# Modulated transformer block with four feed-forward layers and two attention mixers

A Trainium2 kernel in Tile, and a series of changes to it. Each change is traced through the code, then its result is given.

The 256 tokens lie in two token tiles of 128 rows in `h`. The normalised, transposed activations are kept as a high and a low part in `nTh` and `nTl`, and weights stream through `rawp` into split pieces, so that `mm3` forms each product from three matmuls accumulated in a PSUM bank. Python generators such as `late`, `hb[0]`, `b0` and `a0` are stepped by `run`, and some are finished by `drain`, which interleaves normalisation, attention and weight preparation with the matmuls. The order in which these statements are issued decides which write a read sees; the framework records each access and makes the engines wait accordingly. Pools with fixed `bufs` per tag bound how many tiles of one tag are live.

## The inputs

The reference program's inputs, by name, type and shape:

~~~text
x: float32 [1, 256, 1024]
c: float32 [1, 1024]
w_ada: float32 [1, 1024, 9216]
b_ada: float32 [1, 9216]
g_pre: float32 [1, 3, 1024]
g_post: float32 [1, 3, 1024]
w_ffn_gate: float32 [1, 2, 1024, 2816]
w_ffn_up: float32 [1, 2, 1024, 2816]
w_ffn_down: float32 [1, 2, 2816, 1024]
w_in: float32 [1, 1024, 3656]
g_kidx: float32 [1, 64]
rel_bias: float32 [32, 8]
g_out_a: float32 [1, 512]
g_out_b: float32 [1, 512]
w_out: float32 [1, 1024, 1024]
c_2: float32 [1, 1024]
positions_2: int32 [1, 256]
ada_w_2: float32 [1, 1024, 9216]
ada_b_2: float32 [1, 9216]
ffn1_norm_2: float32 [1, 1024]
ffn1_w_gate_2: float32 [1, 1024, 2816]
ffn1_w_up_2: float32 [1, 1024, 2816]
ffn1_w_down_2: float32 [1, 2816, 1024]
mix_norm_2: float32 [1, 1024]
w_in_2: float32 [1, 1024, 3232]
q_norm_2: float32 [1, 384]
w_q_up_2: float32 [1, 384, 768]
kv_norm_2: float32 [1, 256]
w_kv_up_2: float32 [1, 256, 1024]
w_fourier_out_2: float32 [1, 512, 1024]
w_mla_out_2: float32 [1, 512, 1024]
w_out_2: float32 [1, 1024, 1024]
ffn2_norm_2: float32 [1, 1024]
ffn2_w_gate_2: float32 [1, 1024, 2816]
ffn2_w_up_2: float32 [1, 1024, 2816]
ffn2_w_down_2: float32 [1, 2816, 1024]
final_norm_2: float32 [1024]
~~~

## The kernel

This version passes the check below. Parts that the changes do not touch are left out, as marked.

~~~python
import math
from contextlib import ExitStack
import numpy as np
import concourse.bass as bass
import concourse.bass_isa as bass_isa
import concourse.tile as tile
from concourse import mybir
from concourse._compat import with_exitstack
F32 = mybir.dt.float32
F32R = mybir.dt.float32r
I32 = mybir.dt.int32
AF = mybir.ActivationFunctionType
OP = mybir.AluOpType
AX = mybir.AxisListType
D = 1024
S = 256
DFF = 2816
NB = DFF // 256
EPS = 1e-6
BIG = 1.0e30
LOW = -3.0e38
TAKEN = -3.3e38
PIECES = 10
AHEAD = 3
MORE = 3
RAWS = 6
class Piece:
    def __init__(self, chunk, lo, n):
        self.chunk, self.lo, self.n = chunk, lo, n
        self.left = chunk.users
        self.h = self.l = None
class Chunk:
    def __init__(self, srcs, a, n, per, users):
        self.srcs, self.a, self.n, self.users = srcs, a, n, users
        self.raw = None
        self.pieces = [Piece(self, i, min(per, a - i)) for i in range(0, a, per)]
        self.steps = len(self.pieces)
class AdaChunk:
    def __init__(self, src, vec, k0):
        self.srcs, self.a, self.n = [(src, 0, 1024)], 1, 1024
        self.vec, self.k0 = vec, k0
        self.raw = None
        self.steps = 1
class FirstAda:
    def __init__(self, srcs, vecs, cg, k0):
        self.srcs, self.a, self.n = srcs, 2, 512
        self.vecs, self.cg, self.k0 = vecs, cg, k0
        self.raw = None
        self.steps = 1
class Vec:
    def __init__(self, p, blk, col, kind, g=None, factor=1.0, first=False):
        self.p = p
        self.blk, self.col, self.kind, self.g, self.factor, self.first = blk, col, kind, g, factor, first
        self.acc = None
        self.nxt = None
        self.ready = False
@with_exitstack
def body(ctx: ExitStack, tc: tile.TileContext, I, K, out, upto=99):
    nc = tc.nc
    PE, ACT, DVE, POOL = nc.tensor, nc.scalar, nc.vector, nc.gpsimd
    cnt = [0]
    def T(pool, shape, dt, tag):
        cnt[0] += 1
        return pool.tile(shape, dt, tag=tag, name=f"{tag}_{cnt[0]}")
    const = ctx.enter_context(tc.tile_pool(name="const", bufs=1))
    rawp = ctx.enter_context(tc.tile_pool(name="rawp", bufs=RAWS))
    wp = ctx.enter_context(tc.tile_pool(name="wp", bufs=PIECES))
    accp = ctx.enter_context(tc.tile_pool(name="accp", bufs=2))
    modp = ctx.enter_context(tc.tile_pool(name="modp", bufs=1))
    nrm = ctx.enter_context(tc.tile_pool(name="nrm", bufs=2))
    ps = ctx.enter_context(tc.tile_pool(name="ps", bufs=2, space=bass.MemoryType.PSUM))
    dram = ctx.enter_context(tc.tile_pool(name="dram", bufs=1, space=bass.MemoryType.DRAM))
    def bank(tag):
        cnt[0] += 1
        return ps.tile([128, 512], F32, tag=tag, name=f"{tag}_{cnt[0]}", bufs=4 if tag == "acc" else 2)
    ctx.enter_context(tc.manual_schedule())
    h = const.tile([128, 2, D], F32, name="h")
    nTh = const.tile([128, 2, 8, 128], F32R, name="nTh")
    nTl = const.tile([128, 2, 8, 128], F32R, name="nTl")
    ident = const.tile([128, 128], F32, name="ident")
    mhalf = const.tile([128, 1], F32, name="mhalf")
    cvec = const.tile([128, 2, 8], F32, name="cvec")
    gcol = const.tile([128, 6, 8], F32, name="gcol")
    ones = const.tile([128, 1], F32, name="ones")
    cosb = const.tile([128, 2, 16], F32, name="cosb")
    sinb = const.tile([128, 2, 16], F32, name="sinb")
    def rows(ap, k0, a, c0, n):
        return ap[k0 * 128:(k0 + a) * 128, c0:c0 + n].rearrange("(k p) c -> p k c", p=128)
    W = {}
    def gu_chunks(key, b, g, u):
        cs = [Chunk([(rows(g, k0, 2, b * 256, 256), 0, 256), (rows(u, k0, 2, b * 256, 256), 256, 256)],
                    2, 512, 2, 2) for k0 in (0, 2, 4, 6)]
        W[key, "gu", b] = [p for c in cs for p in c.pieces]
        return cs
    def mat_chunks(key, ap, kt, c0, n, users, k00=0):
        step = max(1, 1024 // n)
        per = max(1, 1024 // n)
        cs = []
        for k0 in range(0, kt, step):
            a = min(step, kt - k0)
            cs.append(Chunk([(rows(ap, k00 + k0, a, c0, n), 0, n)], a, n, per, users))
        W[key] = [p for c in cs for p in c.pieces]
        return cs
# ... lines 104 to 114 left out
        def group(cg):
            cs = []
            for k0 in (0, 2, 4, 6):
                src = [(rows(ada[0], k0, 2, v.col * 1024 + cg * 256, 256), o, 256) for v, o in ((S0, 0), (A0, 256))]
                cs.append(FirstAda(src, (S0, A0), cg, k0))
            return cs
# ... lines 121 to 144 left out
    def ada_chunks(v):
        return [AdaChunk(rows(ada[v.blk], k, 1, v.col * 1024, 1024), v, k) for k in range(8)]
# ... lines 147 to 168 left out
    def spread(ws, as_, start, by):
        out, done = [], 0
        for i, c in enumerate(ws):
            out.append(c)
            want = max(0, min(len(as_), int(((i + 1) / len(ws) - start) / (by - start) * len(as_))))
            while done < want:
                out.append(as_[done])
                done += 1
        return out
# ... lines 178 to 184 left out
    def load_more():
        while st["load"] < len(loads):
# ... lines 187 to 190 left out
            elif st["more"] < MORE and more and st["load"] < first_loads:
                c.pool = "more"
                cnt[0] += 1
                c.raw = more[0].tile([128, 1024], F32, tag="more", name=f"more_{cnt[0]}", bufs=MORE)
# ... lines 195 to 203 left out
    def finished(c):
        c.todo -= 1
        if c.todo == 0:
            st[c.pool] -= 1
            load_more()
# ... lines 209 to 212 left out
    def vec_init(v):
        settle()
        v.acc = T(accp, [128, 1024], F32, "acc")
        POOL.memset(v.acc, 0.0)
        (POOL if v.first else nc.sync).dma_start(v.acc[0:1, :], adb[v.blk][:, v.col * 1024:(v.col + 1) * 1024])
    mod = {}
    def vec_finish(v):
        def reduce(q):
# ... lines 221 to 224 left out
            if q == 3 and v.kind == "G":
                mod["G"] = v.m
                if v.g is not None:
                    nc.sync.dma_start(v.acc, v.g.partition_broadcast(128))
        def scale(q):
            m = v.m[:, q * 256:(q + 1) * 256]
            POOL.tensor_scalar(m, m, v.factor, 1.0, op0=OP.mult, op1=OP.mult)
            if v.g is not None:
                POOL.tensor_tensor(m, m, v.acc[:, q * 256:(q + 1) * 256], op=OP.mult)
        def column():
            cnt[0] += 1
            c = modp.tile([128, 8], F32, tag="col" + v.kind, name=f"col_{cnt[0]}", bufs=2)
# ... lines 237 to 242 left out
        def by_matmul():
            cnt[0] += 1
            c = modp.tile([128, 8], F32, tag="col" + v.kind, name=f"col_{cnt[0]}", bufs=2)
# ... lines 246 to 251 left out
            else:
                ACT.activation(c, p[:, 0:8], AF.Copy)
        v.ready = True
        if v.kind != "G" and phase[0] in (1, 4):
            jobs.extend([lambda: None] * 4 + [by_matmul])
            return
        for q in range(4):
            jobs.append(lambda q=q: reduce(q))
        if v.kind == "G":
            for q in range(4):
                jobs.append(lambda q=q: scale(q))
        else:
            jobs.append(column)
    def settle(n=99):
        while n > 0 and jobs:
            jobs.pop(0)()
            n -= 1
    def step(eng=None):
# ... lines 270 to 277 left out
        elif isinstance(c, AdaChunk):
# ... lines 279 to 281 left out
            DVE.scalar_tensor_tensor(v.acc, c.view[:, i, :], cvec[:, v.blk, k:k + 1], v.acc,
                                     op0=OP.mult, op1=OP.add)
            if k == 4 and v.nxt is not None and v.nxt.acc is None:
                vec_init(v.nxt)
            if k == 7:
                vec_finish(v)
            r = 0
        else:
# ... lines 290 to 294 left out
            ACT.activation(hi, src, AF.Copy)
            if eng is None and share[0]:
                share[1] = (share[1] + 1) % share[0]
                eng = POOL if share[1] == 0 else DVE
# ... lines 299 to 305 left out
    def blocked():
        if st["item"] >= len(items):
            return True
        c, i = items[st["item"]]
        return isinstance(c, Chunk) and st["live"] >= PIECES
    def tick(n=1, eng=None):
        while n > 0 and not blocked():
            n -= step(eng)
        if calm[0]:
            settle(1)
    phase = [0]
    def close():
        calm[0] = False
        for v in phase_vecs[phase[0]]:
            while not vecs[v].ready:
                assert not blocked(), "modulation waits for room"
                step()
        settle()
        phase[0] += 1
    def need(p, eng=None):
        while p.h is None:
            assert not blocked(), "weights wait for room"
            step(eng)
    def done(p):
        p.left -= 1
        if p.left == 0:
            st["live"] -= 1
    def mm3(o, ah, al, bh, bl, first, last):
        PE.matmul(o, ah, bh, start=first, stop=False)
        PE.matmul(o, al, bh, start=False, stop=False)
        PE.matmul(o, ah, bl, start=False, stop=last)
    def run(gen, n):
        for _ in range(n):
            if next(gen, "end") == "end":
                return False
        return True
    def every(gen, *ns):
        for n in ns:
            run(gen, n)
            yield
    def drain(gen):
        for _ in gen:
            pass
    def rstd_of(ssum, add):
        v = T(nrm, [128, 1], F32, "ms")
        r = T(nrm, [128, 1], F32, "rs")
        POOL.tensor_scalar(v, ssum[:, 0:1], ssum[:, 1:2], add, op0=OP.add, op1=OP.add)
        POOL.tensor_tensor(r, v, mhalf, op=OP.pow)
        return r
    def squares(src, ssum, c, n=512):
        cnt[0] += 1
        junk = nrm.tile([128, 512], F32, tag="junk", name=f"junk_{cnt[0]}", bufs=1)
        ACT.activation(junk[:, :n], src, AF.Square, accum_out=ssum[:, c:c + 1])
    rst = {}
    def stats(t):
        ssum = T(nrm, [128, 2], F32, "ss")
        for c in range(2):
            squares(h[:, t, c * 512:(c + 1) * 512], ssum, c)
        rst[t] = rstd_of(ssum, 1024 * EPS)
    def update(t, accs, post):
        G = mod["G"]
# ... lines 367 to 401 left out
    def affine(t, q, src):
        n = T(nrm, [128, 256], F32, "nq")
        p = phase[0]
        if p in pend:
            pend.pop(p)()
        for i in range(2):
            k = 2 * q + i
# ... lines 409 to 414 left out
    def split_T(hi, lo, pt, n):
        src = pt[:, :n].rearrange("p (a b) -> p a b", b=128)
        ACT.activation(hi, src, AF.Copy)
        DVE.tensor_tensor(lo, src, hi.bitcast(F32), op=OP.subtract)
    def ffn(key, post, late, ahead=lambda: modulated(0)):
        with tc.tile_pool(name=key, bufs=2) as fp:
# ... lines 421 to 441 left out
            def up1(b, t=1):
                hh = T(fp, [128, 256], F32, f"hh{t}")
                DVE.tensor_tensor(hh, hts[t, b], gus[t, b][:, 256:512], op=OP.mult)
                hts[t, b] = hh
            def tr(t, b):
# ... lines 447 to 451 left out
                hi = fp.tile([128, 2, 128], F32R, tag=f"hth{t}", name=f"hth{cnt[0]}", bufs=3)
                lo = fp.tile([128, 2, 128], F32R, tag=f"htl{t}", name=f"htl{cnt[0]}", bufs=3)
                split_T(hi, lo, pt, 256)
                hts[t, b] = hi, lo
            def dn(t, b, tk=True, part=(0, 2)):
                if b == 0 and part[0] == 0:
                    acc[t] = [bank("acc"), bank("acc")]
                hi, lo = hts[t, b]
                for kk in range(*part):
                    p = W[key, "d", b][kk]
                    need(p)
                    for c in range(2):
                        cs = slice(c * 512, (c + 1) * 512)
                        mm3(acc[t][c], hi[:, kk, :], lo[:, kk, :], p.h[:, 0, cs], p.l[:, 0, cs],
                            b == 0 and kk == 0, b == NB - 1 and kk == 1)
                    done(p)
                if tk:
                    tick()
            if late is None:
                opening(gu, tr, dn)
            else:
                run(late, 1)
                gu(0, 0, 0, 2), gu(0, 0, 2, 4, False)
                tick(2, POOL)
                run(late, 1)
                gu(0, 1, 0, 2, False), tr(0, 0)
                run(late, 1)
                tick(1)
                run(late, 1)
                gu(0, 1, 2, 4, False)
                dn(0, 0, False, (0, 1))
                run(late, 1)
                dn(0, 0, False, (1, 2))
                drain(late)
                gu(1, 0, 0, 2), tr(0, 1), gu(1, 0, 2, 4), dn(0, 1)
                gu(1, 1, 0, 2), tr(1, 0), gu(1, 1, 2, 4), dn(1, 0)
            for b in range(AHEAD if late is None else 2, NB - 1):
                calm[0] = b < NB - 2
                if late is None and b == AHEAD + 3:
                    drain(an)
                if late is None and b == AHEAD:
                    an = angles()
                    run(an, 1)
# ... lines 495 to 509 left out
            dn(1, b - 1, False, (1, 2))
            if ahead is not None:
                m0 = ahead()
                run(m0, 1)
# ... lines 514 to 527 left out
    POOL.memset(ident, 0.0)
    POOL.affine_select(out=ident, in_=ident, compare_op=OP.not_equal, fill=1.0, base=0,
                       pattern=[[-1, 128]], channel_multiplier=1)
    POOL.memset(mhalf, -0.5)
# ... lines 532 to 538 left out
    def opening(gu, tr, dn):
        with tc.tile_pool(name="start", bufs=1) as sp:
            more.append(sp)
            load_more()
            for t in range(2):
# ... lines 544 to 556 left out
            def columns(cg):
# ... lines 558 to 568 left out
                n = sp.tile([128, 2, 256], F32, tag="n", name=f"n_{cnt[0]}", bufs=2)
# ... lines 570 to 577 left out
            def low(cg, n):
                for e in range(2):
                    k = 2 * cg + e
                    DVE.tensor_tensor(nTl[:, :, k, :], n[:, e, :].rearrange("p (t q) -> p t q", t=2),
                                      nTh[:, :, k, :].bitcast(F32), op=OP.subtract)
            def upto_ada(cg):
                while isinstance(items[st["item"]][0], FirstAda) and items[st["item"]][0].cg <= cg:
                    step()
            upto_ada(0)
            step()
            n = columns(0)
            for cg in range(4):
# ... lines 590 to 592 left out
                for b in range(AHEAD):
                    need(W["f0", "gu", b][cg], POOL if b else None)
                    if cg == 3:
                        need(W["f0", "gu", AHEAD - 1][cg])
                        need(W["f0", "d", 0][0] if b < 2 else W["f0", "d", 0][1])
                    if b == AHEAD - 1 and cg < 3:
                        upto_ada(cg + 1)
                        need(W["f0", "gu", 0][cg + 1])
# ... lines 601 to 608 left out
    def angles():
        with tc.tile_pool(name="angles", bufs=1) as sp:
# ... lines 611 to 644 left out
    def between(acc, post):
        yield from update(1, acc, post)
        yield from modulated(1)
    def leave():
        for t in range(2):
            nc.sync.dma_start(out[t * 128:(t + 1) * 128, :], h[:, t, :])
    acc = ffn("f0", True, None)
    if upto == 1:
        drain(update(1, acc, True))
        leave()
        return
    late = between(acc, True)
    def unit(t, key, n, o, aside=None):
        k = 0
        for p in W[key]:
            need(p)
            for kk in range(p.n):
                mm3(o, nTh[:, t, k, :], nTl[:, t, k, :], p.h[:, kk, :], p.l[:, kk, :], k == 0, k == 7)
                k += 1
                if k % 4 == 0 and n > 256:
                    tick()
            done(p)
            if aside is not None:
                run(aside, 1)
        tick()
    def stationary(key, dst, scale):
# ... lines 671 to 690 left out
    def out_part(t, accs, key, oh, ol, first, last):
        n = len(W[key])
        for k, p in enumerate(W[key]):
            need(p)
            for c in range(2):
                cs = slice(c * 512, (c + 1) * 512)
                mm3(accs[c], oh(t, k), ol(t, k), p.h[:, 0, cs], p.l[:, 0, cs], first and k == 0, last and k == n - 1)
            done(p)
            if k % 2:
                tick()
            yield
    def mix1(late):
        with tc.tile_pool(name="m4", bufs=8) as m4, tc.tile_pool(name="m1", bufs=1) as m1, \
                tc.tile_pool(name="m2", bufs=4) as m2:
# ... lines 705 to 711 left out
            nc.sync.dma_start(gk, I["g_kidx"].partition_broadcast(128))
            va, vb = big([128, 2, 512]), big([128, 2, 512])
            def head(i):
                return 2 * (i % 4) + i // 4
            def place(i):
                return slice((i // 4) * 64, (i // 4) * 64 + 64), i % 4
            tri = T(m1, [128, 128], F32, "tri")
            nones = T(m1, [128, 128], F32, "nones")
            POOL.memset(nones, -1.0)
            POOL.affine_select(out=tri, in_=nones, compare_op=OP.is_ge, fill=0.0, base=0,
                               pattern=[[-1, 128]], channel_multiplier=1)
            after32 = tmp(128)
            POOL.memset(after32, 0.0)
            POOL.affine_select(out=after32, in_=after32, compare_op=OP.is_ge, fill=-float(2 ** 100), base=-1,
                               pattern=[[1, 128]], channel_multiplier=-1)
            after = T(m1, [128, 128], F32R, "after")
# ... lines 728 to 731 left out
            POOL.memset(causal, 0.0)
            POOL.affine_select(out=causal, in_=causal, compare_op=OP.is_ge, fill=LOW, base=128,
                               pattern=[[-1, 256]], channel_multiplier=1)
            kiT = T(m1, [128, 256], F32, "kiT")
            wi = T(m1, [128, 2, 8], F32, "wi")
            def proj_v(t, key, dst, aside=None):
                o = bank("gu")
                unit(t, key, 512, o, aside)
                ACT.activation(dst[:, t, :], o, AF.Copy)
            def proj_ki(t):
                o = bank("gu")
                unit(t, "kiwi", 72, o[:, :72])
                ssum = T(nrm, [128, 2], F32, "ss")
                squares(o[:, 0:64], ssum, 0, 64)
# ... lines 746 to 754 left out
            def ki_T(t, kin):
                pt = bank("tr")
                PE.transpose(pt[:, :128], kin, ident)
                ACT.activation(kiT[:, t * 128:(t + 1) * 128], pt[:, :128], AF.Copy)
            run(late, 1)
            proj_v(0, "va", va, every(late, 1, 0, 1, 1))
            proj_v(0, "vb", vb, every(late, 1, 0, 0, 9))
            kin0 = proj_ki(0)
            drain(late)
            ACT.preload_act_table_set("natural_log_exp_and_others")
            proj_v(1, "va", va), proj_v(1, "vb", vb)
            kin1 = proj_ki(1)
            calm[0] = True
# ... lines 768 to 777 left out
            bdr = dram.tile([8, 128, 384], F32, name="bdr")
# ... lines 779 to 781 left out
            sc = {0: T(m1, [128, 128], F32, "sc0"), 1: T(m1, [128, 256], F32, "sc1")}
            for t, nh in ((1, 2), (0, 4)):
                w = 512 // nh
                for h0 in range(0, 8, nh):
                    o = bank("acc")
                    for e in range(nh):
                        pr, ct = place(h0 + e)
                        PE.matmul(o[:, e * w:(e + 1) * w], qiT[pr, ct, t * 128:(t + 1) * 128], kiT[pr, 0:w],
                                  start=True, stop=True)
                    rl = tmp(512)
                    ACT.activation(rl, o, AF.Relu)
                    for e in range(nh):
                        DVE.scalar_tensor_tensor(sc[t], rl[:, e * w:(e + 1) * w], wi[:, t, head(h0 + e):head(h0 + e) + 1],
                                                 sc[t] if h0 + e else causal[:, 256 - w:256], op0=OP.mult, op1=OP.add)
                    run(qb, 1)
            keep = {t: T(m1, [128, 128 + 128 * t], F32R, f"keep{t}") for t in range(2)}
# ... lines 798 to 809 left out
            def load_bias():
                q = len(bias)
                bias.append(big([128, 4, 256]))
                nc.sync.dma_start(bias[q], bass.AP(tensor=bdr.tensor, offset=bdr.offset + 127 + q * 128 * 384,
                                                ap=[[383, 128], [2 * 128 * 384, 4], [1, 256]]))
# ... lines 815 to 822 left out
            def filler():
                for _ in qa:
                    yield
                    run(ch[1], 1)
                for _ in ka:
                    yield
                    run(ch[0], 1)
                    run(ch[1], 1)
            fl = filler()
            def sb_z(g):
# ... lines 833 to 843 left out
                L = tmp(768)
# ... lines 845 to 861 left out
            def sb_o(g, zB, aT):
                for e in range(2):
# ... lines 864 to 868 left out
                    PE.matmul(o1, aT[:, 512 + e * 128:512 + e * 128 + 128], vb[:, 1, hs], start=False, stop=True)
                h0 = head(2 * g)
                DVE.tensor_copy(ob.rearrange("p t (h d) -> p t h d", d=64)[:, :, h0:h0 + 3:2, :],
                                zB[:, 256:512].rearrange("p (t e d) -> p t e d", t=2, e=2))
            def head_norm(t, o, gi, k0):
                ssum = T(nrm, [128, 2], F32, "ss")
                squares(o[:, t, :], ssum, 0)
                v = T(nrm, [128, 1], F32, "ms")
                r = T(nrm, [128, 1], F32, "rs")
                DVE.tensor_scalar(v, ssum[:, 0:1], 1.0 / 512, EPS, op0=OP.mult, op1=OP.add)
                POOL.tensor_tensor(r, v, mhalf, op=OP.pow)
                on = T(nrm, [128, 512], F32, "u")
                DVE.scalar_tensor_tensor(on, o[:, t, :], r, gob[:, gi, :], op0=OP.mult, op1=OP.mult)
                yield
                pt = bank("tr")
                for i in range(4):
                    PE.transpose(pt[:, i * 128:(i + 1) * 128], on[:, i * 128:(i + 1) * 128], ident)
                split_T(nTh[:, t, k0:k0 + 4, :], nTl[:, t, k0:k0 + 4, :], pt, 512)
                yield
            def logits(t, h0):
                nh = 4 - 2 * t
                w = 128 * (t + 1)
                o = bank("gu")
                for e in range(nh):
                    pr, ct = place(h0 + e)
                    PE.matmul(o[:, e * w:(e + 1) * w], qaT[pr, ct, t * 128:(t + 1) * 128], kaT[pr, ct, 0:w],
                              start=e == 0, stop=False, skip_group_check=True)
                PE.matmul(o.rearrange("p (e s) -> p e s", s=w), identr, keep[t].unsqueeze(1).to_broadcast([128, nh, w]),
                          start=False, stop=True, skip_group_check=True)
                lg = tmp(512)
                lg3 = lg.rearrange("p (e s) -> p e s", s=w)
                DVE.tensor_tensor(lg3, o.rearrange("p (e s) -> p e s", s=w),
                                  bias[h0 // 4][:, h0 % 4:h0 % 4 + nh, 256 - w:256], op=OP.add)
                nm = T(m2, [128, 4], F32, "nm")
                DVE.tensor_reduce(nm[:, :nh], lg3, op=OP.max, axis=AX.X, negate=True)
                for e in range(nh):
                    ACT.activation(lg3[:, e, :], lg3[:, e, :], AF.Exp, bias=nm[:, e:e + 1],
                                   accum_out=den[t][:, head(h0 + e):head(h0 + e) + 1])
                return lg
            def weigh(t, h0, p, o, v):
                nh = 4 - 2 * t
                pt = bank("tr")
                for i in range(4):
                    PE.transpose(pt[:, i * 128:(i + 1) * 128], p[:, i * 128:(i + 1) * 128], ident)
                pT = tmp(512)
                ACT.activation(pT, pt, AF.Copy)
                yield
                for e in range(nh):
                    hs = slice(head(h0 + e) * 64, head(h0 + e) * 64 + 64)
                    for s in range(t + 1):
                        i = e * (t + 1) + s
                        PE.matmul(o[:, hs], pT[:, i * 128:(i + 1) * 128], v[:, s, hs], start=s == 0, stop=s == t)
                yield
            den = {t: T(m1, [128, 8], F32, f"den{t}") for t in range(2)}
            rec = {t: T(m1, [128, 8], F32, f"rec{t}") for t in range(2)}
            seq = [(0, 0), (0, 4), (1, 0), (1, 2), (1, 4), (1, 6)]
            z = {0: sb_z(0)}
            run(fl, 1)
            z[1] = sb_z(1)
            a = {}
            for g in range(4):
                run(fl, 1)
                a[g] = sb_a(g, *z[g])
                if g < 3:
                    run(fl, 1)
                else:
                    drain(fl)
                    lgs = {seq[0]: logits(*seq[0])}
                sb_o(g, z[g][1], a[g])
                if g + 2 < 4:
                    z[g + 2] = sb_z(g + 2)
                if g == 1:
                    load_bias()
                    gob = big([128, 2, 512])
                    for i, nme in enumerate(("g_out_a", "g_out_b")):
                        nc.sync.dma_start(gob[:, i, :], I[nme].partition_broadcast(128))
            share[0] = 0
            close()
            hb = [head_norm(t, ob, 1, 4) for t in range(2)]
            run(hb[0], 1)
            run(hb[1], 1)
            oa = big([128, 2, 512])
            acc0 = [bank("acc"), bank("acc")]
            b0 = out_part(0, acc0, "wob", lambda t, k: nTh[:, t, 4 + k, :], lambda t, k: nTl[:, t, 4 + k, :], True, False)
            ops = {}
            run(hb[0], 1)
            run(hb[1], 1)
            prev = None
            ha = None
            def finish(t):
                DVE.reciprocal(rec[t], den[t])
                DVE.tensor_tensor(oa[:, t, :].rearrange("p (h d) -> p h d", d=64), ops[t].rearrange("p (h d) -> p h d", d=64),
                                  rec[t].unsqueeze(2).to_broadcast([128, 8, 64]), op=OP.mult)
                return head_norm(t, oa, 0, 0)
            norms = {}
            a0 = out_part(0, acc0, "woa", lambda t, k: nTh[:, t, k, :], lambda t, k: nTl[:, t, k, :], False, True)
            for i, (t, h0) in enumerate(seq):
                if i + 1 < len(seq):
                    lgs[seq[i + 1]] = logits(*seq[i + 1])
                if i != 2:
                    run(b0, 1)
                if h0 == 0:
                    ops[t] = bank("acc")
                wg = weigh(t, h0, lgs.pop((t, h0)), ops[t], va)
                run(wg, 1)
                if prev is not None:
                    drain(prev)
                    if i == 2:
                        norms[0] = finish(0)
                        run(norms[0], 1)
                if i == 4:
                    drain(norms[0])
                prev = wg
                tick()
            run(a0, 1)
            drain(prev)
            norms[1] = finish(1)
            run(norms[1], 1)
            drain(a0)
            fin0 = update(0, acc0, True)
            drain(norms[1])
            acc1 = [bank("acc"), bank("acc")]
            p1 = out_part(1, acc1, "wob", lambda t, k: nTh[:, t, 4 + k, :], lambda t, k: nTl[:, t, 4 + k, :], True, False)
            while run(p1, 1):
                run(fin0, 1)
            drain(fin0)
            p1 = out_part(1, acc1, "woa", lambda t, k: nTh[:, t, k, :], lambda t, k: nTl[:, t, k, :], False, True)
            run(p1, 2)
            m0 = modulated(0)
            run(m0, 1)
            run(p1, 1)
            drain(m0)
            drain(p1)
            return acc1
    acc = mix1(late)
    if upto == 2:
        drain(update(1, acc, True))
        leave()
        return
    late = between(acc, True)
    acc = ffn("f1", True, late)
    if upto == 3:
        drain(update(1, acc, True))
        leave()
        return
    late = between(acc, True)
    acc = ffn("f2", False, late)
    if upto == 4:
        drain(update(1, acc, False))
        leave()
        return
    late = between(acc, False)
    def mix2(late):
        with tc.tile_pool(name="x4", bufs=11) as x4, tc.tile_pool(name="x1", bufs=1) as x1p, \
                tc.tile_pool(name="x2", bufs=3) as x2:
# ... lines 1024 to 1028 left out
            U = big([128, 2, 512])
            cs = big([128, 2, 512])
            nc.sync.dma_start(cs, K["k_cs"].rearrange("(t p) c -> p t c", p=128))
            cd = big([128, 256])
            nc.sync.dma_start(cd, K["k_cd"])
            kr = T(x1p, [128, 2, 32], F32, "kr")
            th = {"a": {}, "b": {}}
            lat, qs, ks = {}, {}, {}
            def rope(dst, src, t, heads):
                c = cosb[:, t, :].unsqueeze(1).to_broadcast([128, heads, 16])
                s = sinb[:, t, :].unsqueeze(1).to_broadcast([128, heads, 16])
                x1, x2_ = src[:, :, 0:16], src[:, :, 16:32]
                a = tmp(heads * 32).rearrange("p (a b) -> p a b", b=32)
                DVE.tensor_tensor(a[:, :, 0:16], x2_, s, op=OP.mult)
                DVE.tensor_tensor(a[:, :, 16:32], x1, s, op=OP.mult)
                DVE.tensor_tensor(dst[:, :, 0:16], x1, c, op=OP.mult)
                DVE.tensor_tensor(dst[:, :, 16:32], x2_, c, op=OP.mult)
                DVE.tensor_tensor(dst[:, :, 0:16], dst[:, :, 0:16], a[:, :, 0:16], op=OP.subtract)
                DVE.tensor_tensor(dst[:, :, 16:32], dst[:, :, 16:32], a[:, :, 16:32], op=OP.add)
            def latents(t):
                o = bank("gu")
                unit(t, "z1a", 512, o)
                o2 = bank("gu")
                unit(t, "z1b", 160, o2[:, :160])
                ssum = T(nrm, [128, 4], F32, "ss4")
                squares(o[:, 0:384], ssum, 0, 384)
                squares(o[:, 384:512], ssum, 1, 128)
                squares(o2[:, 0:128], ssum, 2, 128)
                ms = T(nrm, [128, 2], F32, "ms2")
                r = T(nrm, [128, 2], F32, "rs2")
                DVE.tensor_scalar(ms[:, 0:1], ssum[:, 0:1], 1.0 / 384, EPS, op0=OP.mult, op1=OP.add)
                DVE.tensor_tensor(ms[:, 1:2], ssum[:, 1:2], ssum[:, 2:3], op=OP.add)
                DVE.tensor_scalar(ms[:, 1:2], ms[:, 1:2], 1.0 / 256, EPS, op0=OP.mult, op1=OP.add)
                for i in range(2):
                    POOL.tensor_tensor(r[:, i:i + 1], ms[:, i:i + 1], mhalf, op=OP.pow)
                l = big([128, 640])
                DVE.scalar_tensor_tensor(l[:, 0:384], o[:, 0:384], r[:, 0:1], gl[:, 0:384], op0=OP.mult, op1=OP.mult)
                DVE.scalar_tensor_tensor(l[:, 384:512], o[:, 384:512], r[:, 1:2], gl[:, 384:512], op0=OP.mult, op1=OP.mult)
                DVE.scalar_tensor_tensor(l[:, 512:640], o2[:, 0:128], r[:, 1:2], gl[:, 512:640], op0=OP.mult, op1=OP.mult)
                rope(kr[:, t:t + 1, :], o2[:, 128:160].unsqueeze(1), t, 1)
                lat[t] = l
            def four_in(t):
                o = bank("gu")
                unit(t, "uf", 512, o)
                ACT.activation(U[:, t, :], o, AF.Copy)
            qlh, qll = big([128, 2, 3, 128], F32R), big([128, 2, 3, 128], F32R)
            kl2 = big([128, 2, 2, 2, 128], F32R)
            klh, kll = kl2[:, 0], kl2[:, 1]
            def lat_T(t):
                l = lat[t]
                pt = bank("tr")
                for i in range(3):
                    PE.transpose(pt[:, i * 128:(i + 1) * 128], l[:, i * 128:(i + 1) * 128], ident)
                split_T(qlh[:, t], qll[:, t], pt, 384)
                pt = bank("tr")
                for i in range(2):
                    PE.transpose(pt[:, i * 128:(i + 1) * 128], l[:, 384 + i * 128:512 + i * 128], ident)
                split_T(klh[:, t], kll[:, t], pt, 256)
            def up(t):
                qs[t], ks[t] = big([128, 8, 96]), big([128, 8, 96])
                oq = [bank("acc"), bank("acc")]
                for k, p in enumerate(W["qup"]):
# ... lines 1091 to 1098 left out
                tick()
                ok = [bank("acc"), bank("acc")]
                for k, p in enumerate(W["kvup"]):
                    need(p)
                    for c in range(2):
                        mm3(ok[c], klh[:, t, k, :], kll[:, t, k, :], p.h[:, 0, c * 512:(c + 1) * 512],
                            p.l[:, 0, c * 512:(c + 1) * 512], k == 0, k == 1)
                    done(p)
                for c in range(2):
                    o3 = ok[c].rearrange("p (a b) -> p a b", b=128)
                    ACT.activation(ks[t][:, c * 4:c * 4 + 4, 0:64], o3[:, :, 0:64], AF.Copy)
                    DVE.tensor_copy(v[:, t, c * 256:(c + 1) * 256].rearrange("p (a b) -> p a b", b=64), o3[:, :, 64:128])
                DVE.tensor_copy(ks[t][:, :, 64:96], kr[:, t:t + 1, :].to_broadcast([128, 8, 32]))
                qr = tmp(256).rearrange("p (a b) -> p a b", b=32)
                rope(qr, qs[t][:, :, 64:96], t, 8)
                DVE.tensor_copy(qs[t][:, :, 64:96], qr)
                tick()
            run(late, 1)
            latents(0)
            run(late, 3)
            four_in(0)
            drain(late)
            latents(1)
            calm[0] = True
            four_in(1)
            lat_T(0)
            fTh, fTl = big([128, 4, 256], F32R), big([128, 4, 256], F32R)
            def four1(g):
                o = bank("acc")
                for s in range(2):
                    PE.matmul(o, U[:, s, g * 128:(g + 1) * 128], cs[:, s, :], start=s == 0, stop=s == 1)
                ab = tmp(512)
                ACT.activation(ab, o, AF.Copy)
                return ab
            fo = [None, None]
            def four2(g, ab):
                if g % 2 == 0:
                    fo[0] = bank("tr")
                o = fo[0][:, (g % 2) * 256:(g % 2) * 256 + 256]
                PE.matmul(o, cd[:, 0:128], ab[:, 0:256], start=True, stop=False)
                PE.matmul(o, cd[:, 128:256], ab[:, 256:512], start=False, stop=True)
# ... lines 1140 to 1174 left out
            def head_T(src, dst, t):
                for c in range(2):
                    pt = bank("tr")
                    for i in range(4):
                        PE.transpose(pt[:96, i * 128:(i + 1) * 128], src[t][:, c * 4 + i, :], ident)
                    ACT.activation(dst[c][:, :, t * 128:(t + 1) * 128],
                                   pt[:96, :].rearrange("p (a b) -> p a b", b=128), AF.Copy)
# ... lines 1182 to 1189 left out
            def fourier_out():
                for t in range(2):
                    accs = [bank("acc"), bank("acc")]
                    yield from out_part(t, accs, "wf", lambda t, k: fTh[:, k, t * 128:(t + 1) * 128],
                                        lambda t, k: fTl[:, k, t * 128:(t + 1) * 128], True, True)
                    for c in range(2):
                        w = th["a"][t][:, c * 512:(c + 1) * 512]
                        DVE.scalar_tensor_tensor(w, w, 1.0, accs[c], op0=OP.add, op1=OP.mult)
            gb = gates("b")
            def filler():
                yield from fourier_out()
                yield from gb
# ... lines 1202 to 1204 left out
            oT = {}
            def scores(t, h0):
                o = bank("gu")
                for e in range(2):
                    PE.matmul(o[:, e * 256:(e + 1) * 256], qT[h0 // 4][:, h0 % 4 + e, t * 128:(t + 1) * 128],
                              kT[h0 // 4][:, h0 % 4 + e, :],
                              start=True, stop=True)
                nm = T(x2, [128, 2], F32, "nm")
                DVE.tensor_reduce(nm, o.rearrange("p (e s) -> p e s", s=256), op=OP.max, axis=AX.X, negate=True)
                p = tmp(512)
                for e in range(2):
                    ACT.activation(p[:, e * 256:(e + 1) * 256], o[:, e * 256:(e + 1) * 256], AF.Exp, bias=nm[:, e:e + 1],
                                   accum_out=den[t][:, h0 + e:h0 + e + 1])
                return p
            def weigh(t, h0, p, o):
                pt = bank("tr")
                for i in range(4):
                    PE.transpose(pt[:, i * 128:(i + 1) * 128], p[:, i * 128:(i + 1) * 128], ident)
                pT = tmp(512)
                ACT.activation(pT, pt, AF.Copy)
                yield
                for e in range(2):
                    hs = slice((h0 + e) * 64, (h0 + e + 1) * 64)
                    for s in range(2):
                        i = e * 2 + s
                        PE.matmul(o[:, hs], pT[:, i * 128:(i + 1) * 128], v[:, s, hs], start=s == 0, stop=s == 1)
                yield
            def attend(t):
                o = bank("acc")
                p = scores(t, 0)
                prev = None
                for h0 in range(0, 8, 2):
                    run(fl, 1)
                    nxt = scores(t, h0 + 2) if h0 < 6 else None
                    wg = weigh(t, h0, p, o)
                    run(wg, 1)
                    run(fl, 1)
                    if prev is not None:
                        drain(prev)
                    prev = wg
                    p = nxt
                drain(prev)
# ... lines 1247 to 1260 left out
            def mla_out(t):
                accs = [bank("acc"), bank("acc")]
                drain(out_part(t, accs, "wm", lambda t, k: oT[t][0][:, k, :], lambda t, k: oT[t][1][:, k, :], True, True))
                for c in range(2):
                    cc = slice(c * 512, (c + 1) * 512)
                    w = th["b"][t][:, cc]
                    DVE.scalar_tensor_tensor(w, w, 1.0, accs[c], op0=OP.add, op1=OP.mult)
                    DVE.tensor_tensor(w, w, th["a"][t][:, cc], op=OP.add)
            def y_T(t):
                for c in range(2):
                    pt = bank("tr")
                    for i in range(4):
                        PE.transpose(pt[:, i * 128:(i + 1) * 128], th["b"][t][:, c * 512 + i * 128:c * 512 + i * 128 + 128],
                                     ident)
                    split_T(nTh[:, t, c * 4:c * 4 + 4, :], nTl[:, t, c * 4:c * 4 + 4, :], pt, 512)
# ... lines 1276 to 1295 left out
            return accs[1]
    acc = mix2(late)
    if upto == 5:
        drain(update(1, acc, False))
        leave()
        return
    late = between(acc, False)
    def last_opening():
        yield from late
        mod["F"] = T(modp, [128, 1024], F32, "modT")
        nc.sync.dma_start(mod["F"], I["final_norm_2"].partition_broadcast(128))
        POOL.tensor_scalar(mod["F"], mod["F"], 32.0, 1.0, op0=OP.mult, op1=OP.mult)
    acc = ffn("f3", False, last_opening(), None)
    def final(t):
        for c in range(2):
            cs = slice(c * 512, (c + 1) * 512)
            u = T(nrm, [128, 512], F32, "u")
            DVE.scalar_tensor_tensor(u, h[:, t, cs], rst[t], mod["F"][:, cs], op0=OP.mult, op1=OP.mult)
            nc.sync.dma_start(out[t * 128:(t + 1) * 128, cs], u)
# ... lines 1315 to 1317 left out
NAMES = ["x", "c", "w_ada", "b_ada", "g_pre", "g_post", "w_ffn_gate", "w_ffn_up", "w_ffn_down", "w_in", "g_kidx",
# ... lines 1319 to 1322 left out
DROP = {"x", "w_ada", "g_pre", "g_post", "w_ffn_gate", "w_ffn_up", "w_ffn_down", "w_in", "w_out", "ada_w_2",
# ... lines 1324 to 1341 left out
def kernel(upto=99, **inputs):
# ... lines 1343 to 1346 left out
    for n in NAMES:
        a = np.ascontiguousarray(inputs[n])
        arrays["in_" + n] = a
        ap = nc.dram_tensor("in_" + n, a.shape, mybir.dt.from_np(a.dtype), kind="ExternalInput").ap()
        if n in DROP:
            ap = ap[0]
        if len(ap.shape) == 1:
            ap = ap.unsqueeze(0)
        I[n] = ap
    for n, a in tables().items():
        arrays[n] = np.ascontiguousarray(a)
        K[n] = nc.dram_tensor(n, a.shape, F32, kind="ExternalInput").ap()
    o = nc.dram_tensor("out", (1, S, D), F32, kind="ExternalOutput").ap()
# ... lines 1360 to 1364 left out
~~~

## The check

Each version is built for the chip and then run in the instruction-level simulator with its race detector on. The run must end, and the outputs must be finite and agree with the reference within bounds. A version can fail by a data race (a PSUM bank conflict among them), a semaphore race, a deadlock, NaN or inf, wrong values, a read of memory that it has not written, or a refusal by the build. The simulator fills memory that was never written with NaN and refuses most reads of bytes that still belong to an earlier tile. Tile gives a tile its slot at its first write; tiles of one tag take their slots in the order in which the code first writes them, while other ready work may be reordered; a deadlock over slots is found when the kernel is built.

## Change 1, to the kernel above

~~~diff
--- before.py
+++ after.py
@@ -901,10 +901,11 @@
                                   bias[h0 // 4][:, h0 % 4:h0 % 4 + nh, 256 - w:256], op=OP.add)
                 nm = T(m2, [128, 4], F32, "nm")
                 DVE.tensor_reduce(nm[:, :nh], lg3, op=OP.max, axis=AX.X, negate=True)
-                for e in range(nh):
+                return lg, lg3, nm
+            def exps(t, h0, lg, lg3, nm):
+                for e in range(4 - 2 * t):
                     ACT.activation(lg3[:, e, :], lg3[:, e, :], AF.Exp, bias=nm[:, e:e + 1],
                                    accum_out=den[t][:, head(h0 + e):head(h0 + e) + 1])
-                return lg
             def weigh(t, h0, p, o, v):
                 nh = 4 - 2 * t
                 pt = bank("tr")
@@ -951,10 +952,7 @@
             acc0 = [bank("acc"), bank("acc")]
             b0 = out_part(0, acc0, "wob", lambda t, k: nTh[:, t, 4 + k, :], lambda t, k: nTl[:, t, 4 + k, :], True, False)
             ops = {}
-            run(hb[0], 1)
-            run(hb[1], 1)
             prev = None
-            ha = None
             def finish(t):
                 DVE.reciprocal(rec[t], den[t])
                 DVE.tensor_tensor(oa[:, t, :].rearrange("p (h d) -> p h d", d=64), ops[t].rearrange("p (h d) -> p h d", d=64),
@@ -962,15 +960,31 @@
                 return head_norm(t, oa, 0, 0)
             norms = {}
             a0 = out_part(0, acc0, "woa", lambda t, k: nTh[:, t, k, :], lambda t, k: nTl[:, t, k, :], False, True)
+            FA = (0, 0, 0, 0, 2, 0)
+            FB = (0, 1, 1, 1, 0, 0)
+            XE = 1
+            ready = []
+            def fill(n):
+                for _ in range(n):
+                    if not run(b0, 1) and ready:
+                        run(a0, 1)
             for i, (t, h0) in enumerate(seq):
                 if i + 1 < len(seq):
                     lgs[seq[i + 1]] = logits(*seq[i + 1])
-                if i != 2:
-                    run(b0, 1)
+                    if not XE:
+                        exps(*seq[i + 1], *lgs[seq[i + 1]])
+                if i == 0:
+                    run(hb[0], 1)
+                fill(FA[i])
                 if h0 == 0:
                     ops[t] = bank("acc")
-                wg = weigh(t, h0, lgs.pop((t, h0)), ops[t], va)
+                wg = weigh(t, h0, lgs.pop((t, h0))[0], ops[t], va)
                 run(wg, 1)
+                if i + 1 < len(seq) and XE:
+                    exps(*seq[i + 1], *lgs[seq[i + 1]])
+                if i in (1, 3):
+                    run(hb[1], 1)
+                fill(FB[i])
                 if prev is not None:
                     drain(prev)
                     if i == 2:
~~~

The change splits the `AF.Exp` activations out of `logits` into a new function `exps`, and moves the second stages of `hb` and the `b0` steps to new points in the `seq` loop. Two things are to be checked: whether `nTh` and `nTl` hold the normalised `ob` columns before `b0` reads them, and whether `exps` has run for every entry of `seq` before `weigh` and `finish` use its results.

`head_norm` writes `on` before its first `yield` and fills `nTh[:, t, k0:k0 + 4, :]` through `split_T` before its second. Both `hb` generators take the first stage ahead of the loop. `hb[0]` takes the second at `i == 0` and `hb[1]` at `i` = 1, and the first `b0` step is `fill(FB[i])` with `i` = 1. The reads through `4 + k` follow the writes.

`logits` now returns `lg, lg3, nm`, and `exps` holds the exponentials together with the writes into `den[t]`. The loop calls it for `seq[i + 1]`, which is `seq[1]` to `seq[5]`; the pair `(0, 0)` gets `logits` only. `head` maps 4..7 to columns 1, 3, 5, 7, which `(0, 4)` writes. Columns 0, 2, 4, 6 of `den[0]` stay unwritten.

At `i` = 0 `weigh` transposes raw logits, a legal read with wrong values. At `i == 2` `finish(0)` issues `DVE.reciprocal(rec[t], den[t])` over all eight columns, so four unwritten columns are read and the run stops there. A chip would divide by stale bytes.

Verdict: it reads memory that it has not written, or goes out of bounds.

Result: the version read memory that it had not written, or went out of bounds.

~~~text
RuntimeError: Attempt to read data for sbuf tensor den0_637_3006 (id: 584) accessed memory that's potentially conflicting with
  - xn0_25_164 (line 64, id: 39)
~~~

## Change 2, to the kernel above

~~~diff
--- before.py
+++ after.py
@@ -901,10 +901,11 @@
                                   bias[h0 // 4][:, h0 % 4:h0 % 4 + nh, 256 - w:256], op=OP.add)
                 nm = T(m2, [128, 4], F32, "nm")
                 DVE.tensor_reduce(nm[:, :nh], lg3, op=OP.max, axis=AX.X, negate=True)
-                for e in range(nh):
+                return lg, lg3, nm
+            def exps(t, h0, lg, lg3, nm):
+                for e in range(4 - 2 * t):
                     ACT.activation(lg3[:, e, :], lg3[:, e, :], AF.Exp, bias=nm[:, e:e + 1],
                                    accum_out=den[t][:, head(h0 + e):head(h0 + e) + 1])
-                return lg
             def weigh(t, h0, p, o, v):
                 nh = 4 - 2 * t
                 pt = bank("tr")
@@ -946,15 +947,12 @@
             close()
             hb = [head_norm(t, ob, 1, 4) for t in range(2)]
             run(hb[0], 1)
-            run(hb[1], 1)
+            exps(*seq[0], *lgs[seq[0]])
             oa = big([128, 2, 512])
             acc0 = [bank("acc"), bank("acc")]
             b0 = out_part(0, acc0, "wob", lambda t, k: nTh[:, t, 4 + k, :], lambda t, k: nTl[:, t, 4 + k, :], True, False)
             ops = {}
-            run(hb[0], 1)
-            run(hb[1], 1)
             prev = None
-            ha = None
             def finish(t):
                 DVE.reciprocal(rec[t], den[t])
                 DVE.tensor_tensor(oa[:, t, :].rearrange("p (h d) -> p h d", d=64), ops[t].rearrange("p (h d) -> p h d", d=64),
@@ -962,15 +960,31 @@
                 return head_norm(t, oa, 0, 0)
             norms = {}
             a0 = out_part(0, acc0, "woa", lambda t, k: nTh[:, t, k, :], lambda t, k: nTl[:, t, k, :], False, True)
+            FA = (0, 0, 0, 0, 2, 0)
+            FB = (0, 1, 1, 1, 0, 0)
+            XE = 1
+            ready = []
+            def fill(n):
+                for _ in range(n):
+                    if not run(b0, 1) and ready:
+                        run(a0, 1)
             for i, (t, h0) in enumerate(seq):
                 if i + 1 < len(seq):
                     lgs[seq[i + 1]] = logits(*seq[i + 1])
-                if i != 2:
-                    run(b0, 1)
+                    if not XE:
+                        exps(*seq[i + 1], *lgs[seq[i + 1]])
+                if i == 0:
+                    run(hb[0], 1)
+                fill(FA[i])
                 if h0 == 0:
                     ops[t] = bank("acc")
-                wg = weigh(t, h0, lgs.pop((t, h0)), ops[t], va)
+                wg = weigh(t, h0, lgs.pop((t, h0))[0], ops[t], va)
                 run(wg, 1)
+                if i + 1 < len(seq) and XE:
+                    exps(*seq[i + 1], *lgs[seq[i + 1]])
+                if i in (1, 3):
+                    run(hb[1], 1)
+                fill(FB[i])
                 if prev is not None:
                     drain(prev)
                     if i == 2:
@@ -978,9 +992,10 @@
                         run(norms[0], 1)
                 if i == 4:
                     drain(norms[0])
+                    ready.append(0)
                 prev = wg
                 tick()
-            run(a0, 1)
+            drain(b0)
             drain(prev)
             norms[1] = finish(1)
             run(norms[1], 1)
@@ -1045,9 +1060,9 @@
                 DVE.tensor_tensor(dst[:, :, 16:32], x2_, c, op=OP.mult)
                 DVE.tensor_tensor(dst[:, :, 0:16], dst[:, :, 0:16], a[:, :, 0:16], op=OP.subtract)
                 DVE.tensor_tensor(dst[:, :, 16:32], dst[:, :, 16:32], a[:, :, 16:32], op=OP.add)
-            def latents(t):
+            def latents(t, aside=None):
                 o = bank("gu")
-                unit(t, "z1a", 512, o)
+                unit(t, "z1a", 512, o, aside)
                 o2 = bank("gu")
                 unit(t, "z1b", 160, o2[:, :160])
                 ssum = T(nrm, [128, 4], F32, "ss4")
@@ -1067,9 +1082,9 @@
                 DVE.scalar_tensor_tensor(l[:, 512:640], o2[:, 0:128], r[:, 1:2], gl[:, 512:640], op0=OP.mult, op1=OP.mult)
                 rope(kr[:, t:t + 1, :], o2[:, 128:160].unsqueeze(1), t, 1)
                 lat[t] = l
-            def four_in(t):
+            def four_in(t, aside=None):
                 o = bank("gu")
-                unit(t, "uf", 512, o)
+                unit(t, "uf", 512, o, aside)
                 ACT.activation(U[:, t, :], o, AF.Copy)
             qlh, qll = big([128, 2, 3, 128], F32R), big([128, 2, 3, 128], F32R)
             kl2 = big([128, 2, 2, 2, 128], F32R)
@@ -1114,10 +1129,10 @@
                 DVE.tensor_copy(qs[t][:, :, 64:96], qr)
                 tick()
             run(late, 1)
-            latents(0)
-            run(late, 3)
-            four_in(0)
+            latents(0, every(late, 0, 1, 0, 1))
+            four_in(0, every(late, 0, 0, 1, 9))
             drain(late)
+            ACT.preload_act_table_set("exp_and_others")
             latents(1)
             calm[0] = True
             four_in(1)
~~~

The change splits `exps` out of `logits`, reschedules `hb`, `b0` and `a0` in `mix1`, and spreads `late` through `latents(0)` and `four_in(0)` in `mix2`. Two things are to be checked: whether both stages of `hb[1]` run before `p1` reads `nTh[:, 1, 4 + k, :]`, and whether `late` has written token tile 1 of `nTh` and `nTl` before `latents(1)` reads it.

`if i in (1, 3): run(hb[1], 1)` gives `hb[1]` two steps. At `i` = 1 it writes `on`; at `i` = 3 it transposes `on`, and `split_T` fills columns 4 to 7 of token tile 1. `p1` is created after the loop, so its reads come later. `hb[0]` fills its columns at `i` = 0, ahead of the first `b0` step at `i` = 1. `ready` gets its entry after the last `fill` that asks for steps, so `a0` first runs at `drain(a0)`, after `drain(norms[0])`. Tag `u` has two slots: `hb[0]` last reads its tile at `i` = 0, before `norms[0]` writes a third at `i` = 2, and `hb[1]` last reads its own at `i` = 3, before `finish(1)`. `exps` runs for `seq[0]` ahead of the loop and for `seq[1]` to `seq[5]` inside it, each before the matching `weigh`, so `finish` finds all eight columns of `den[t]` written.

`late` is `update(1, acc, post)` followed by `modulated(1)`. While `every` advances it between pieces, `unit(0, ...)` reads `nTh[:, 0, k, :]`, the other token tile, and accumulates into its own `gu` bank. However many steps remain after `four_in(0)`, `drain(late)` exhausts the generator. Only then does `latents(1)` issue matmuls on `nTh[:, 1, k, :]`, and these wait for the recorded writes.

Verdict: it passes the check.

Result: the version passed the check.

## Change 3, on top of change 2

~~~diff
--- before.py
+++ after.py
@@ -963,10 +963,9 @@
             FA = (0, 0, 0, 0, 2, 0)
             FB = (0, 1, 1, 1, 0, 0)
             XE = 1
-            ready = []
             def fill(n):
                 for _ in range(n):
-                    if not run(b0, 1) and ready:
+                    if not run(b0, 1) and 0 in norms:
                         run(a0, 1)
             for i, (t, h0) in enumerate(seq):
                 if i + 1 < len(seq):
@@ -992,7 +991,6 @@
                         run(norms[0], 1)
                 if i == 4:
                     drain(norms[0])
-                    ready.append(0)
                 prev = wg
                 tick()
             drain(b0)
~~~

The change removes the list `ready` and lets `fill` step `a0` once `b0` is exhausted and `norms` holds key 0. Two things are to be checked: whether every `b0` matmul into `acc0` precedes the first from `a0`, and whether the second stage of `norms[0]` has written `nTh[:, 0, 0:4, :]` and `nTl[:, 0, 0:4, :]` before any `a0` step reads them.

A `b0` step handles one 128-row piece of `wob`. `ob` has 512 columns per token tile, so there are four pieces, at indices 4 to 7 of `nTh`. `fill` steps `b0` once at `i` = 1, 2 and 3, and `FA[4]` asks for two steps. The first of these issues piece four; the second finds the generator at its end. The Trainium skill's page on TensorE states that matmuls start and complete in program order, so every `b0` matmul into `acc0` precedes any from `a0`.

`norms[0]` is assigned at `i == 2`, where `finish(0)` and the first stage of its `head_norm` run; that stage writes `on` but not `nTh` or `nTl`. The second stage, with `split_T` into columns 0 to 3, runs at `drain(norms[0])` under `if i == 4`, near the end of that pass.

`fill(FA[i])` stands near the start of the same pass. Its second step sees `0 in norms` true and runs `a0` once, so six matmuls read `nTh[:, 0, 0, :]` and `nTl[:, 0, 0, :]` while these still hold the projection inputs. The later write waits for that read. `acc0` adds a wrong product for token tile 0.

Verdict: it gives wrong values.

Result: the version gave wrong values.

~~~text
output 0 (1, 256, 1024): relative error 8.072e-01 (under 2e-2 is asked for); farthest at (0, 117, 650): 64.8833999633789 for -24.812925338745117
~~~

## Change 4, on top of change 2

~~~diff
--- before.py
+++ after.py
@@ -992,10 +992,9 @@
                         run(norms[0], 1)
                 if i == 4:
                     drain(norms[0])
-                    ready.append(0)
                 prev = wg
                 tick()
-            drain(b0)
+            run(a0, 1)
             drain(prev)
             norms[1] = finish(1)
             run(norms[1], 1)
~~~

The change drops `ready.append(0)` and replaces `drain(b0)` after the `seq` loop with one step of `a0`. Two things are to be checked: whether the `fill` calls in the loop have issued every `b0` matmul into `acc0` before that step, and whether `norms[0]` has written the columns of `nTh` and `nTl` that `a0` reads there.

`b0` covers the four pieces of `wob`: 512 columns of `ob` in blocks of 128, at indices 4 to 7 of `nTh`. `FB` gives one step each at `i` = 1, 2 and 3, and `FA[4]` gives two. Four steps issue pieces 0 to 3, six matmuls each, and the fifth meets the generator's end. With `ready` empty, that fifth call steps nothing else. All 24 matmuls therefore stand before `run(a0, 1)`, and the Trainium skill's page on TensorE says matmuls complete in program order. `a0` is built with `first` False, so it adds to the sums in `acc0`.

The step of `a0` reads `nTh[:, 0, 0, :]` and its `nTl` partner. `finish(0)` and the first stage of `norms[0]` run at `i == 2`, after `drain(prev)` has issued the value matmuls of `(0, 4)`. `drain(norms[0])` at `i == 4` runs the transposes and `split_T` into columns 0 to 3. The loop has one more pass before `run(a0, 1)`, so the read follows the recorded write. `drain(a0)` later issues the other three pieces, and the last carries `stop`.

Verdict: it passes the check.

Result: the version passed the check.

## Change 5, to the kernel above

~~~diff
--- before.py
+++ after.py
@@ -951,10 +951,7 @@
             acc0 = [bank("acc"), bank("acc")]
             b0 = out_part(0, acc0, "wob", lambda t, k: nTh[:, t, 4 + k, :], lambda t, k: nTl[:, t, 4 + k, :], True, False)
             ops = {}
-            run(hb[0], 1)
-            run(hb[1], 1)
             prev = None
-            ha = None
             def finish(t):
                 DVE.reciprocal(rec[t], den[t])
                 DVE.tensor_tensor(oa[:, t, :].rearrange("p (h d) -> p h d", d=64), ops[t].rearrange("p (h d) -> p h d", d=64),
~~~

The change removes the second pair of `run(hb[0], 1)` and `run(hb[1], 1)` calls in `mix1`, together with the assignment `ha = None`. Two things are to be checked: whether `nTh[:, t, 4 + k, :]` and `nTl[:, t, 4 + k, :]` hold the normalised `ob` when `b0` and `p1` read them, and whether the `u` tiles of `hb` free their slots for later `head_norm` calls.

`head_norm(t, ob, 1, 4)` is a generator with two stages. Up to its first `yield` it squares `o[:, t, :]` and writes `on`. Between the two yields stand `PE.transpose` on `on` and `split_T(nTh[:, t, k0:k0 + 4, :], nTl[:, t, k0:k0 + 4, :], pt, 512)`, with `k0` = 4. After the change each `hb` generator gets one `run(..., 1)`, so both stop at the first `yield`, and the transposes and `split_T` are never issued.

`b0` reads `nTh[:, 0, 4 + k, :]` and `p1` over `wob` reads `nTh[:, 1, 4 + k, :]`, for `k` = 0 to 3. `finish` builds `head_norm(t, oa, 0, 0)`, which fills columns 0 to 3 only. Columns 4 to 7 keep the written activations that the projections in `unit` consumed, so the reads are legal and `wob` multiplies the wrong operand in both token tiles.

For tag `u`, `nrm` has two slots. A release depends on the accesses issued, here only the `DVE.scalar_tensor_tensor` that wrote `on`, so the tiles of `norms` get their slots. The kernel ends, with the `ob` branch missing from `acc0` and `acc1`.

Verdict: it gives wrong values.

Result: the version gave wrong values.

~~~text
output 0 (1, 256, 1024): relative error 1.199e+00 (under 2e-2 is asked for); farthest at (0, 144, 782): 58.06912612915039 for -44.31306457519531
~~~
